# A change to a kernel

A Trainium2 kernel in raw Bass for eight cores. Each change is traced through the code before it is run; then its result is given, and at the end why.

## The inputs

From the reference program:

~~~python
D_MODEL = 1024
BATCH = 1
SEQ = 512
DEPTH = 2
Q_BLOCK = 128
SB_HEADS = 8
SB_HEAD_DIM = 64
MLA_HEADS = 8
MLA_NOPE_DIM = 64
MLA_ROPE_DIM = 32
MLA_V_DIM = 64
MLA_Q_RANK = 768
MLA_KV_RANK = 256
ROPE_THETA = 10000.0
CONV_WIDTH = D_MODEL
CONV_K = 3
D_FF = 2816
LN_EPS = 1e-5
RMS_EPS = 1e-6
DEEPNORM_ALPHA = (2 * DEPTH) ** 0.25
DEEPNORM_BETA = (8 * DEPTH) ** -0.25
N_EVEN = (DEPTH + 1) // 2
N_ODD = DEPTH // 2
SB_WIDTH = SB_HEADS * SB_HEAD_DIM
MLA_WIDTH = MLA_HEADS * MLA_V_DIM
MIX_IN_SPLITS = (SB_WIDTH, 2 * SB_WIDTH, 3 * SB_WIDTH,
                 3 * SB_WIDTH + MLA_Q_RANK, 3 * SB_WIDTH + MLA_Q_RANK + MLA_KV_RANK)
MIX_IN_WIDTH = 3 * SB_WIDTH + MLA_Q_RANK + MLA_KV_RANK + MLA_ROPE_DIM
kernel_name = "hybrid_stickbreak_mla_shortconv_macaron"
_drawn_inputs = setup_inputs
def setup_inputs(seed: int = 0) -> dict:
    key = jax.random.key(seed)
    ks = jax.random.split(key, 16)
    n = lambda k, shape: jax.random.normal(k, shape, jnp.float32)
    mix_out_in = SB_WIDTH + MLA_WIDTH
    return {
        "x": n(ks[0], (BATCH, SEQ, D_MODEL)),
        "ln_g": 1.0 + 0.02 * n(ks[1], (DEPTH, 3, D_MODEL)),
        "ln_b": 0.02 * n(ks[2], (DEPTH, 3, D_MODEL)),
        "ffn_w_gate": _dense(ks[3], (DEPTH, 2, D_MODEL, D_FF), D_MODEL),
        "ffn_w_up": _dense(ks[4], (DEPTH, 2, D_MODEL, D_FF), D_MODEL),
        "ffn_w_down": _dense(ks[5], (DEPTH, 2, D_FF, D_MODEL), D_FF, DEEPNORM_BETA),
        "mix_w_in": _dense(ks[6], (N_EVEN, D_MODEL, MIX_IN_WIDTH), D_MODEL),
        "mla_q_norm_g": 1.0 + 0.02 * n(ks[7], (N_EVEN, MLA_Q_RANK)),
        "mla_w_uq": _dense(ks[8], (N_EVEN, MLA_Q_RANK, MLA_HEADS * (MLA_NOPE_DIM + MLA_ROPE_DIM)), MLA_Q_RANK),
        "mla_kv_norm_g": 1.0 + 0.02 * n(ks[9], (N_EVEN, MLA_KV_RANK)),
        "mla_w_ukv": _dense(ks[10], (N_EVEN, MLA_KV_RANK, MLA_HEADS * (MLA_NOPE_DIM + MLA_V_DIM)), MLA_KV_RANK),
        "mix_w_out": _dense(ks[11], (N_EVEN, mix_out_in, D_MODEL), mix_out_in, DEEPNORM_BETA),
        "conv_w_in": _dense(ks[12], (N_ODD, D_MODEL, 3 * CONV_WIDTH), D_MODEL),
        "conv_w": _dense(ks[13], (N_ODD, CONV_K, CONV_WIDTH), CONV_K),
        "conv_w_out": _dense(ks[14], (N_ODD, CONV_WIDTH, D_MODEL), CONV_WIDTH, DEEPNORM_BETA),
    }
def setup_inputs(seed=0):
    import zlib
    import numpy as np
    out = dict(_drawn_inputs(seed))
    spreads = {}
    factors = {'mla_q_norm_g': 8.0, 'mla_kv_norm_g': 8.0}
    for name, (base, spread) in spreads.items():
        noise = np.random.default_rng([zlib.crc32(name.encode()), seed]).standard_normal(out[name].shape)
        drawn = base * np.exp(spread * noise) if base else spread * noise
        out[name] = __import__('jax').numpy.asarray(drawn.astype(out[name].dtype))
    for name, factor in factors.items():
        out[name] = (out[name] * factor).astype(out[name].dtype)
    return out
~~~

## The kernel

This version passes the check below. Parts that the changes do not touch are left out, as marked.

~~~python
from contextlib import ExitStack
import numpy as np
import concourse.bass as bass
from concourse import mybir
F32 = mybir.dt.float32
F32R = mybir.dt.float32r
ALU = mybir.AluOpType
ACT = mybir.ActivationFunctionType
AX = mybir.AxisListType
CORES = 8
P = 128
S = 512
D = 1024
F = 2816
KT = D // P
TT = S // P
FT = F // P
HALF = D // 2
OWN = S // CORES
HALO = 2
R = OWN + HALO
UNIT = 2048
SLOTS = 3
CHUNK = 256
CHUNKS = F // CHUNK
# ... lines 26 to 28 left out
SPLIT_STAGE = 4
LN_EPS = 1e-5
RMS_EPS = 1e-6
SB_W = 512
# ... lines 33 to 35 left out
ROT = ROPE // 2
MQ = HD + ROPE
Q_RANK = 768
QK = Q_RANK // P
KV_RANK = 256
KVK = KV_RANK // P
CKV = KV_RANK + ROPE
# ... lines 43 to 48 stand in the diff
U_GATE_UP, U_DOWN = 0, 2 * CHUNKS
U_CQ = 3 * CHUNKS
U_QSB = U_CQ + 4
U_CKV = U_QSB + 2
U_UQ = U_CKV + 2
U_KSB = U_UQ + 3
U_UKV = U_KSB + 2
# ... lines 56 to 59 left out
U_CONV = U_FFN3 + 3 * CHUNKS
U_COUT = U_CONV + 12
U_FFN4 = U_COUT + 4
# ... lines 63 to 66 left out
for _u in range(U_CKV, U_UQ):
    WIDTH[_u] = 4 * CKV
STAGE_LAST = (U_CQ - 1, U_FFN2 - 1, U_FFN3 - 1, U_CONV - 1, U_FFN4 - 1, UNITS - 1)
BLOCKS = 5
MORE = 9
BLOCK0, MORE0 = SLOTS, SLOTS + BLOCKS
# ... lines 73 to 84 stand in the diff
    slot += [block[PRE_SPLIT[u][0]] for u in sorted(PRE_SPLIT)]
    slot += [0, 1, block[4], 2, 0, 1, block[1], block[4], 2, 0, 1, more[6], more[4], 2, block[2], more[8], 0, 1, more[6],
             block[3], more[0], more[1], block[4], more[2], more[3], more[4], 2, block[0], more[5], block[2], more[7],
             block[1]]
    def by_age(slots):
        return sorted(slots, key=lambda s: max(u for u in range(len(slot)) if slot[u] == s))
    ring, start = by_age(range(FREED0)), len(slot)
    while len(slot) < U_COUT:
# ... lines 93 to 95 left out
    while len(slot) < UNITS:
        s = min(free, key=lambda n: (free[n], n))
        free[s] = len(slot) + 0.5
        slot.append(s)
    return slot, [slot[1:u + 1].count(slot[u]) for u in range(UNITS)]
RAW_SLOT, RAW_FILL = raw_slots()
def w_before(u):
# ... lines 103 to 109 stand in the diff
C_IDENT = 0
C_HALO_FIRST = P
C_MIXER = C_HALO_FIRST + R + -(P + R) % 8
C_TRI, C_ONES, C_OWN_ROWS, C_REST_COLS, C_TRI_OWN = (C_MIXER + P * n for n in range(5))
C_KEEP = C_MIXER + 5 * P
C_PEN = C_KEEP + TT * R
# ... lines 116 to 122 left out
K4 = KT // 2
# ... lines 124 to 145 left out
def build_trunk(nc, x, stream, ln_first, ln_rows, q_norm_g, kv_norm_g, taps_in, consts, out):
    with ExitStack() as ctx:
        at = [16512]
        def place(name, shape, dt, offset=None):
            size = int(np.prod(shape[1:])) * 4
            if offset is None:
                offset = at[0]
                at[0] += size + -size % 32
            return nc.alloc_sbuf_tensor_at(name, shape, dt, offset=offset)
        def sem(name):
            return ctx.enter_context(nc.semaphore(name))
# ... lines 157 to 170 left out
        taps = place("taps", [P, 3, KT], F32)
# ... lines 172 to 187 left out
        xT = place("xT", [P, TT, 2, KT, P], F32R)
        xn = place("xn", [P, TT, D], F32)
        h = place("h", [P, FT, S], F32)
        left_at = at[0]
        h_up = place("h_up", [P, 2, S], F32, left_at)
        more_left_at = left_at + 8448
        tail_at = more_left_at + 4 * UNIT
        KB = 1024
        left_hi = [place(f"left_hi{n}", [P, 2, S], F32R, left_at + at_n) for n, at_n in enumerate((14 * KB, 0))]
        left_lo = [place(f"left_lo{n}", [P, 2, S], F32R, left_at + at_n) for n, at_n in enumerate((18 * KB, 4 * KB))]
        block_at_x = {"B11": z0, "B21": z0 + 8 * KB, "T1": z0 + 16 * KB, "T2": z0 + 24 * KB, "B22": z0 + 32 * KB,
                      "T3": z0 + 40 * KB, "B12": z0 + 84 * KB, "T4": left_at + 4 * KB}
        xb_hi = {b: place(f"{b}_hi", [P, K4, TOK], F32R, o) for b, o in block_at_x.items()}
        xb_lo = {b: place(f"{b}_lo", [P, K4, TOK], F32R, o + 4 * KB) for b, o in block_at_x.items()}
        xb_full = {b: place(f"{b}_full", [P, K4, TOK], F32, block_at_x[b] + 4 * KB) for b in ("T1", "T2", "T3", "T4")}
        xb_full.update({b: place(f"{b}_full", [P, K4, TOK], F32, o) for b, o in (("B11", z0 + 76 * KB),
                                                                              ("B21", z0 + 80 * KB))})
        down0_hi = place("down0_hi", [P, UNIT], F32R, z0)
        down0_lo = place("down0_lo", [P, UNIT], F32R, z0 + 8 * KB)
        pre_hi = {u: place(f"pre_hi{u}", [P, UNIT], F32R, z0 + 52 * KB + 8 * KB * b[1]) for u, b in PRE_SPLIT.items()}
        pre_lo = {u: place(f"pre_lo{u}", [P, UNIT], F32R, z0 + 52 * KB + 8 * KB * b[0]) for u, b in PRE_SPLIT.items()}
        spare_at = z0 + 36 * KB
        cq_nat = place("cq_nat", [P, Q_RANK], F32, spare_at)
        qsb_nat = place("qsb_nat", [P, SB_W], F32, spare_at + 3 * KB)
        q_nat = place("q_nat", [P, HEADS, MQ], F32, spare_at + 5 * KB)
        rot = [place(f"rot{n}", [P, HEADS * ROT], F32, spare_at + 8 * KB + 512 * n) for n in range(4)]
        qT_sb = place("qT_sb", [P, GROUP, PW], F32, spare_at + 10 * KB)
        block_at = z0 + 52 * KB
        kT_sb = place("kT_sb", [P, GROUP, S], F32, block_at)
        v_sb = place("v_sb", [P, TT, SB_W], F32, block_at + 8 * KB)
        kT_mla = place("kT_mla", [P, HEADS, S], F32, block_at + 16 * KB)
        v_mla = place("v_mla", [P, TT, SB_W], F32, block_at + 32 * KB)
        qT_mla = place("qT_mla", [P, HEADS, R], F32, spare_at + 12 * KB + 64)
        ckv_nat = place("ckv_nat", [P, TT, CKV], F32, tail_at)
        ckvT_hi = place("ckvT_hi", [P, KVK, S], F32R, gb_at)
        ckvT_lo = place("ckvT_lo", [P, KVK, S], F32R, gb_at + 4 * KB)
        sticks = [place(f"stick{g}", [P, TT, GW], F32, at_g) for g, at_g in enumerate((tail_at, left_at + 4224))]
        sbw = sticks
        prob = [place(f"prob{n}", [P, S], F32, at_n) for n, at_n in
                enumerate((tail_at, tail_at + 2 * KB, tail_at + 4 * KB, spare_at + 8 * KB))]
        pT = [place(f"pT{n}", [P, TT, PAIR, R], F32, left_at + 4224 + 2112 * n) for n in range(2)]
        more_at = [z0 + 8 * KB * n for n in range(4)] + [spare_at, spare_at + 8 * KB, more_left_at, cst_at + 4 * C_MIXER,
                                                       gb_at]
        xo_hi = place("xo_hi", [P, KT, R], F32R, left_at)
        xo_lo = place("xo_lo", [P, KT, R], F32R, left_at + 2112)
        mixT_hi = place("mixT_hi", [P, KT, R], F32R, left_at)
        mixT_lo = place("mixT_lo", [P, KT, R], F32R, left_at + 2112)
        hT_hi = [place(f"hT_hi{n}", [P, 2, R], F32R, left_at + 4224 + 544 * n) for n in range(2)]
        hT_lo = [place(f"hT_lo{n}", [P, 2, R], F32R, left_at + 5312 + 544 * n) for n in range(2)]
        cqT_hi = place("cqT_hi", [P, QK, R], F32R, left_at + 10624)
        cqT_lo = place("cqT_lo", [P, QK, R], F32R, left_at + 12224)
        h_nat = [place(f"h_nat{n}", [P, CHUNK], F32, tail_at + KB * n) for n in range(2)]
        g_nat = place("g_nat", [P, CHUNK], F32, tail_at + 2 * KB)
# ... lines 241 to 248 stand in the diff
        raw += [place(f"raw_block{n}", [P, UNIT], F32, block_at + 8 * KB * n) for n in range(BLOCKS)]
        raw += [place(f"raw_more{n}", [P, UNIT], F32, more_at[n]) for n in range(MORE)]
        raw += [place(f"raw_freed{n}", [P, UNIT], F32, w_at + 8 * KB * (n % 2 * SLOTS + n // 2)) for n in range(2 * SLOTS)]
        ps = ctx.enter_context(nc.psum_tensor("ps", [P, 8, 512], F32))
        ps_flat = ps[:].rearrange("p b n -> p (b n)")
        ident = cst[:, C_IDENT:C_IDENT + P]
# ... lines 255 to 258 left out
        halo_first = cst[0:R, C_HALO_FIRST:C_HALO_FIRST + R]
# ... lines 260 to 278 left out
        unit_done = sem("unit_done")
# ... lines 280 to 291 left out
        xT_hi_done = sem("xT_hi_done")
        xT_ready = sem("xT_ready")
# ... lines 294 to 348 left out
        pT_copied = sem("pT_copied")
        mla_pv_done = sem("mla_pv_done")
        mix_hi_done = sem("mix_hi_done")
        mix_ready = sem("mix_ready")
        g_done = sem("g_done")
        ho_done = sem("ho_done")
# ... lines 355 to 360 stand in the diff
        ub_turned = sem("ub_turned")
        def done(u):
            if u in STAGE_LAST:
                n = STAGE_LAST.index(u)
                return y_done, 2 * TT + 2 * n
            return unit_done, u + 1 - sum(last < u for last in STAGE_LAST)
        def lo_done(u):
            if u in PRE_SPLIT:
                return pre_lo_done, sorted(PRE_SPLIT).index(u) + 1
            return w_lo_done, in_order(u)
        def hi_done(u):
            if u in PRE_SPLIT:
                return pre_hi_done, sorted(PRE_SPLIT).index(u) + 1
            return w_hi_done, in_order(u)
        def split_places(u):
            if u in PRE_SPLIT:
                return pre_hi[u], pre_lo[u]
            return (down0_hi, down0_lo) if u == U_DOWN else (w_hi[u % SLOTS], w_lo[u % SLOTS])
# ... lines 379 to 387 left out
        TURN_BANK = 6
# ... lines 389 to 391 left out
        MLA_S_BANKS, MLA_T_BANKS, MLA_PV_BANKS = (0, 1), (6, 7), (2, 3)
        SB_PV_BANKS = (0, 1)
        CONV_TURN_BANKS = ((3, 6), (7, 0))
        ROWS = {1: R, 2: R, 3: R, 4: OWN, 5: OWN}
        block = ctx.enter_context(nc.Block())
        @block.sync
        def _(sp):
            room = {U_OUT: done(U_UQ + 2), U_OUT + 1: (q_turned, 1), U_OUT + 3: (s_done, GROUP), U_FFN2: done(U_UKV), U_CQ + 3: (left_ready, 3), U_QSB: (left_ready, 7), U_CKV + 1: (left_ready, 11),
                    U_KSB: done(U_CQ + 3),
                    U_FFN2 + 4: (s_done, HEADS), U_FFN2 + 5: (vsb_done, 1), U_FFN2 + 6: (vsb_done, 2), U_FFN2 + 7: (mla_pv_done, GROUP),
                    U_FFN2 + 8: (vsb_done, 3), U_FFN2 + 9: done(U_VSB + 1), U_FFN2 + 12: (z_done, 2), U_FFN2 + 13: (z_done, 2),
                    U_FFN2 + 15: (logw_ready, 2), U_FFN2 + 16: (sb_pv_done, 2)}
            def load_unit(u):
# ... lines 405 to 411 stand in the diff
                    sp.wait_ge(*room[u])
                if u == UNITS - 1:
                    for cut, part in zip(FIRST_CUTS, last_in):
                        sp.dma_start(raw[s][:, cut], stream[u, :, cut]).then_inc(part, 16)
                else:
                    sp.dma_start(raw[s][:, 0:WIDTH[u]], stream[u, :, 0:WIDTH[u]]).then_inc(raw_full[s], 16)
            def load_x(t):
                sp.dma_start(xn[:, t, :], x[t * P:(t + 1) * P, :]).then_inc(x_in[t], 16)
            sp.dma_start(ident, consts[:, C_IDENT:C_IDENT + P]).then_inc(ident_in, 16)
            for half, (cut, part) in enumerate(zip(FIRST_CUTS, first_in)):
                for t in (2 * half, 2 * half + 1):
                    load_x(t)
                sp.dma_start(raw[0][:, cut], stream[0, :, cut]).then_inc(part, 16)
            load_unit(1)
            load_unit(2)
            sp.dma_start(cst[:, P:C_COLS], consts[:, P:C_COLS]).then_inc(consts_in, 16)
            sp.dma_start(taps[:], taps_in).then_inc(consts_in, 16)
            for u in range(SLOTS, UNITS):
                if u == U_DOWN + 2:
                    sp.wait_ge(product_done, products(U_DOWN - 1, D_P3))
                    for t in range(TT):
                        load_x(t)
                if u not in PRE_SPLIT:
# ... lines 435 to 437 left out
            sp.wait_ge(x_done, TT + 2 * OWN_STAGES)
            for half in range(2):
                sp.dma_start(out[:, half * HALF:(half + 1) * HALF],
                             xn[half * OWN:(half + 1) * OWN, 0, 0:HALF]).then_inc(out_stored, 16)
            sp.wait_ge(out_stored, 32)
        @block.tensor
        def _(pe):
# ... lines 445 to 448 left out
            def own_product(bank, n, left, right, first, last):
                return product3(ps[0:R, bank, 0:n], left, right, first, last)
            def own_half(half, bank, n, left, right, first, last):
                rows_h = slice(half * OWN, (half + 1) * OWN)
                return pe.matmul(ps[rows_h, bank, 0:n], left, right, start=first, stop=last,
                                 tile_position=(0, half * OWN), skip_group_check=True)
            def wait_raw(u, parts):
                pe.wait_ge(raw_full[RAW_SLOT[u]], 16 * RAW_FILL[u])
                return raw[RAW_SLOT[u]][:].rearrange("p (k n) -> p k n", k=parts)
            def wait_unit(u):
                pe.wait_ge(*lo_done(u))
            def turn_tile(m, t):
                for kt in range(KT):
                    mm = pe.transpose(ps[:, 2 * t + kt // 4, (kt % 4) * P:(kt % 4 + 1) * P],
                                      xn[:, t, kt * P:(kt + 1) * P], ident)
                    if kt % 4 == 3:
                        mm.then_inc(turned, 1)
            def place_gains(k):
                pe.wait_ge(pick_ready, k)
                if k < SPLIT_STAGE:
# ... lines 469 to 475 left out
            def turn_own(k):
# ... lines 477 to 479 left out
                for kt in range(KT):
# ... lines 481 to 484 left out
                    mm = pe.transpose(ps[:, TURN_BANK + kt // 4, (kt % 4) * n:(kt % 4 + 1) * n],
                                      xn[0:n, 0, kt * P:(kt + 1) * P], ident[0:n, 0:n])
                    if kt % 4 == 3:
                        mm.then_inc(turned, 1)
            def turn_split(k):
# ... lines 490 to 492 left out
                for kt in range(KT // 2):
                    mm = pe.transpose(ps[:, TURN_BANK, kt * P:(kt + 1) * P], xn[:, 0, kt * P:(kt + 1) * P], ident)
# ... lines 495 to 504 left out
            def plain_quarter(u, f, k):
                bank = (1, 5)[u] + 2 * f
                dst = ps[:, bank, k * TOK:(k + 1) * TOK]
                for j in range(2):
                    b = 2 * f + j
                    if u == 0 and k == 0:
                        if f == 0:
                            pe.wait_ge(a_lo_done, j + 1)
                            pe.wait_ge(xb_ready, 3 + j)
                        elif j == 0:
                            pe.wait_ge(w_lo_done, 1)
                    elif u == 0 and f == 0:
                        pe.wait_ge(xb_ready, 7 + j)
# ... lines 518 to 527 stand in the diff
            turn_first(3)
            pe.wait_ge(xb_copied, 4)
            plain_quarter(0, 1, 0)
            plain_quarter(0, 0, 1)
            plain_quarter(0, 1, 1).then_inc(unit_done, 1)
            pe.wait_ge(t_made, 3)
# ... lines 534 to 537 left out
            mm.then_inc(unit_done, 1)
            def product4(u):
# ... lines 540 to 542 left out
                block_product(ps[:, product_banks(u)[2], 0:TOK], left7_hi[u % 2][:, H_A22, :, :],
                              a_lo[u % SLOTS][:, A22, :, :], "T4", False, True).then_inc(unit_done, 1)
            for u in range(FIRST_STRASSEN, U_DOWN):
# ... lines 546 to 563 left out
            product4(U_DOWN - 1)
            def project_down(u, t, half, f, first, last):
                j = u - U_DOWN
# ... lines 567 to 570 left out
            for u in range(U_DOWN, U_CQ - 2):
                wait_unit(u)
                pe.wait_ge(left_ready, u - U_DOWN + 1)
                order = [(t, half) for t in (2, 3, 0, 1) for half in range(2)]
                if u == U_DOWN:
                    order.sort(key=lambda th: th[1])
                for n, (t, half) in enumerate(order):
                    if u == U_DOWN and n % TT == 0:
                        pe.wait_ge(corner_done, corners(U_DOWN - 2 + half, C_21))
                    for f in range(2):
                        mm = project_down(u, t, half, f, u == U_DOWN and f == 0, False)
                mm.then_inc(unit_done, 1)
# ... lines 583 to 589 left out
            def finish_tile(t):
                for half in range(2):
                    for u in (U_CQ - 2, U_CQ - 1) if t else (U_CQ - 1,):
                        for f in range(2):
                            mm = project_down(u, t, half, f, False, u == U_CQ - 1 and f == 1)
                        if u == U_CQ - 2 and (t, half) == (TT - 1, 1):
                            mm.then_inc(unit_done, 1)
# ... lines 597 to 608 left out
            def rank_units(u0, n_units, left, between=None):
                kts = 2 * n_units
                for u in range(u0, u0 + n_units):
                    wait_unit(u)
                    hi, lo = words(u, 2)
                    for k in range(2):
                        kt = 2 * (u - u0) + k
                        for bank, cut in ((0, slice(0, 512)), (1, slice(512, Q_RANK))):
                            mm = own_product(bank, cut.stop - cut.start, left(kt), (hi[:, k, cut], lo[:, k, cut]),
                                             kt == 0, kt == kts - 1)
                    mm.then_inc(unit_done, 1)
                    if between and u == u0 + 1:
                        between()
            def wide_units(u0, bank, left, between=None, halves_ready=None):
                for u in (u0, u0 + 1):
                    if u > u0 and between:
# ... lines 625 to 632 left out
                    mm.then_inc(unit_done, 1)
# ... lines 634 to 643 left out
            pe.wait_ge(xT_ready, 2)
            rank_units(U_CQ, 4, own_left, lambda: turn_next(2))
            pe.wait_ge(xT_ready, 4)
            wide_units(U_QSB, 2, own_left, lambda: turn_next(3))
            for u in (U_CKV, U_CKV + 1):
# ... lines 649 to 652 left out
                for t in range(TT):
                    if u == U_CKV:
                        pe.wait_ge(xT_ready, 6 if t < 2 else 8)
# ... lines 656 to 660 left out
                mm.then_inc(unit_done, 1)
            pe.wait_ge(cqT_ready, 1)
            rank_units(U_UQ, 3, lambda kt: (cqT_hi[:, kt, :], cqT_lo[:, kt, :]))
            def keys(m, n):
# ... lines 665 to 670 left out
                if m == GROUP - 1:
                    mm.then_inc(unit_done, 1)
                elif n == 1:
                    mm.then_inc(ksb_done, 1)
            def values(t, n):
# ... lines 676 to 683 left out
                if t == TT - 1:
                    mm.then_inc(unit_done, 1)
# ... lines 686 to 696 left out
            def latent_values(t):
# ... lines 698 to 703 left out
                mm.then_inc(mv_done if t < TT - 1 else unit_done, 1)
# ... lines 705 to 817 left out
            def out_unit(n):
# ... lines 819 to 829 left out
                if n < 3:
                    mm.then_inc(unit_done, 1)
# ... lines 832 to 857 left out
            def own_ready(k, half):
                pe.wait_ge(xT_ready, 2 * TT + 2 * (k - 2) + half + 1)
# ... lines 860 to 862 left out
            def own_ffn(k, base, nth):
# ... lines 864 to 867 left out
                def gate_up(u, i, k0):
# ... lines 869 to 874 left out
                    mm.then_inc(unit_done, 1)
                def turn_hidden(i):
                    pe.wait_ge(ho_done, CHUNKS * nth + i + 1)
                    for f in range(2):
                        mm = pe.transpose(ps[:, 2 + i % 2, f * rows_n:(f + 1) * rows_n],
                                          h_nat[i % 2][0:rows_n, f * P:(f + 1) * P], ident[0:rows_n, 0:rows_n])
                    mm.then_inc(ho_turned, 1)
                def down(i):
# ... lines 883 to 893 left out
                    if not last:
                        mm.then_inc(unit_done, 1)
# ... lines 896 to 910 left out
            def last_ffn():
                a, b, d = ffn_units(U_FFN4)
                def gate_up(u, i, k0):
                    w = wait_raw(u, 4)
                    for q in range(4):
                        kt = k0 + q
                        for n in range(2):
                            mm = own_half(n, i % 2, CHUNK, xo_own[:, kt, :], w[:, q, n * CHUNK:(n + 1) * CHUNK],
                                          kt == 0, kt == KT - 1)
                    mm.then_inc(unit_done, 1)
                def turn_hidden(i):
                    pe.wait_ge(ho_done, 2 * CHUNKS + i + 1)
                    for f in range(2):
                        mm = pe.transpose(ps[:, 2 + i % 2, f * OWN:(f + 1) * OWN],
                                          h_nat[i % 2][0:OWN, f * P:(f + 1) * P], ident[0:OWN, 0:OWN])
                    mm.then_inc(ho_turned, 1)
                def down(i):
# ... lines 928 to 934 left out
                    for f in range(2):
                        if last:
                            pe.wait_ge(last_in[f], 16)
                        for half in range(2):
                            mm = own_half(half, Y_BANKS[5][half], HALF, hT_own[i % 2][:, f, :],
# ... lines 940 to 942 left out
                    if not last:
                        mm.then_inc(unit_done, 1)
# ... lines 945 to 968 left out
            def conv_out(u):
                w, last = wait_raw(u, 2), u == U_FFN4 - 1
                for k in range(2):
                    kt = 2 * (u - U_COUT) + k
                    for half in range(2):
                        mm = own_half(half, Y_BANKS[4][half], HALF, mix_own[:, kt, :],
                                      w[:, k, half * HALF:(half + 1) * HALF], kt == 0, kt == KT - 1)
                        if kt == KT - 1:
# ... lines 977 to 1000 stand in the diff
            conv_out(U_COUT + 3)
            turn_split(4)
            last_ffn()
        @block.scalar
        def _(act):
            steps = [0]
            def step(inst):
# ... lines 1008 to 1014 stand in the diff
                if W_BEFORE[u] is not None:
                    act.wait_ge(*done(W_BEFORE[u]))
                if u in PRE_SPLIT:
                    act.wait_ge(left_ready, 2 * PRE_SPLIT[u][1] + 3)
                act.activation(split_places(u)[0][:, 0:WIDTH[u]], raw[s][:, 0:WIDTH[u]],
                               ACT.Copy).then_inc(hi_done(u)[0], 1)
            def turn_hi(m, t):
                for half in range(2):
                    act.wait_ge(turned, 2 * m + half + 1)
                    act.activation(xT[:, t, 0, 4 * half:4 * half + 4, :],
                                   ps[:, 2 * t + half, :].rearrange("p (k n) -> p k n", k=4),
                                   ACT.Copy).then_inc(xT_hi_done, 1)
            def turn_own_hi(k):
                for half in range(2):
                    act.wait_ge(turned, 4 * TT + 2 * (k - 1) + half + 1)
                    act.activation(xo_hi[:, 4 * half:4 * half + 4, :],
                                   ps[:, TURN_BANK + half, 0:4 * ROWS[k]].rearrange("p (k n) -> p k n", k=4),
                                   ACT.Copy).then_inc(xT_hi_done, 1)
            def move_high():
                act.activation(xn[OWN:P, 0, 0:HALF], xn[0:OWN, 0, HALF:D], ACT.Copy).then_inc(high_moved, 1)
            def swap_stats(k):
                act.wait_ge(half_stats, k - SPLIT_STAGE + 1)
                act.activation(stats[OWN:P, 1, :], stats[0:OWN, 0, :], ACT.Copy).then_inc(stats_swapped, 1)
            def turn_split_copy(k):
                act.wait_ge(turned, 4 * TT + 2 * k)
                for half in range(2):
                    act.activation(xo_own[:, 4 * half:4 * half + 4, :],
                                   ps[:, TURN_BANK, :].rearrange("p (k h n) -> p h k n", k=4, h=2)[:, half, :, :],
                                   ACT.Copy).then_inc(xT_ready, 1)
            def left_high(j):
                act.wait_ge(h_done, FT if j == 1 else 2 * j + 2)
                if j >= 2:
                    act.wait_ge(*done(U_DOWN + j - 2))
                act.activation(left_hi[j % 2][:], h[:, 2 * j:2 * j + 2, :], ACT.Copy).then_inc(left_hi_done, 1)
            def first_block_hi(t, half):
# ... lines 1050 to 1052 left out
                act.activation(xb_hi[block][:, :, cut], ps[:, 2 * t + half, :].rearrange("p (k n) -> p k n", k=K4),
                               ACT.Copy).then_inc(xb_hi_done, 1)
            def first_block_copy(t, half):
                act.wait_ge(xb_ready, 2 * t + half + 1)
                block = ("B11", "B21")[half] if t < 2 else "T3"
                act.activation(xb_full[block][:, :, t % 2 * P:(t % 2 + 1) * P],
                               ps[:, 2 * t + half, :].rearrange("p (k n) -> p k n", k=K4),
                               ACT.Copy).then_inc(xb_copied, 1)
            def blocks_hi(u, dst, src, signal):
                act.activation(left7_hi[u % 2][:, dst, :, :], blocks4(u)[:, src, :, :], ACT.Copy).then_inc(signal, 1)
# ... lines 1063 to 1084 left out
            for n, block in enumerate(("T1", "T3", "T2", "T4")):
                act.wait_ge(t_made, n + 1)
                act.activation(xb_hi[block][:], xb_full[block][:], ACT.Copy).then_inc(xb_hi_done, 1)
            def a_high(u):
                act.wait_ge(raw_full[RAW_SLOT[u]], 16 * RAW_FILL[u])
                act.wait_ge(*(done(u - 2) if u - 2 < FIRST_STRASSEN else (product_done, products(u - 2, D_P2))))
                blocks_hi(u, slice(H_A11, H_A12 + 1), slice(A11, A12 + 1), a_hi_done)
            def rest_high(u):
                act.wait_ge(*done(u - 2))
                blocks_hi(u, slice(H_A22, H_A22 + 1), slice(A22, A22 + 1), a_hi_done)
                act.wait_ge(sums_ready, u - FIRST_STRASSEN + 1)
                act.activation(left7_hi[u % 2][:, H_S1:H_S4 + 1, :, :], sums[u % 2][:], ACT.Copy).then_inc(w_hi_done, 1)
            def keep_part(u, f, k, n):
                act.wait_ge(product_done, products(u, n))
                act.activation(tile_of(u, f)[:, k * TOK:(k + 1) * TOK], ps[:, product_banks(u)[0], 0:TOK],
                               ACT.Copy).then_inc(part_kept, 1)
            act.wait_ge(*done(0))
# ... lines 1102 to 1104 left out
            for u in range(FIRST_STRASSEN, U_DOWN):
                if u < U_DOWN - 1:
# ... lines 1107 to 1139 left out
            act.wait_ge(*done(U_QSB - 1))
# ... lines 1141 to 1144 left out
            act.wait_ge(*done(U_CKV - 1))
            act.activation(qsb_nat[0:R, :], ps[0:R, 2, :], ACT.Copy, scale=HD ** -0.5).then_inc(qsb_copied, 1)
            split_hi(U_UQ)
            act.wait_ge(cq_turned, 1)
            act.activation(cqT_hi[:], ps[:, 3, 0:QK * R].rearrange("p (k n) -> p k n", k=QK),
                           ACT.Copy).then_inc(cqT_hi_done, 1)
            split_hi(U_UQ + 1)
            split_hi(U_UQ + 2)
            act.wait_ge(*done(U_UQ - 1))
# ... lines 1154 to 1158 left out
            act.wait_ge(*done(U_KSB - 1))
            act.activation(q_nat[0:R, :, 0:HD], ps[0:R, 0, :].rearrange("p (h n) -> p h n", h=HEADS),
                           ACT.Copy).then_inc(qn_copied, 1)
            split_hi(U_UKV)
            act.wait_ge(ckv_turned, 1)
            act.activation(ckvT_hi[:], ps[:, 4:4 + KVK, :], ACT.Copy).then_inc(ckvT_hi_done, 1)
            act.activation(kT_mla[HD:MQ, :, :], ps[HD:MQ, 6, :].unsqueeze(1).broadcast_to([ROPE, HEADS, S]),
                           ACT.Copy).then_inc(kr_placed, 1)
            def keys_copy(m):
                act.wait_ge(ksb_done, m + 1)
                act.activation(kT_sb[:, m, :], ps[:, KSB_BANKS[m], :], ACT.Copy).then_inc(ksb_act, 1)
            def latent_keys_copy(m):
                act.wait_ge(kn_done, m + 1)
                for a in range(2):
                    act.activation(kT_mla[0:HD, 2 * m + a, :], ps[HD * a:HD * a + HD, UKV_BANKS[m % 2], :],
                                   ACT.Copy).then_inc(kn_act, 1)
            def latent_values_copy(t):
                act.wait_ge(mv_done, t + 1)
                act.activation(v_mla[:, t, :], ps[:, UKV_BANKS[t % 2], :], ACT.Copy).then_inc(mv_act, 1)
            def values_copy(t):
                act.wait_ge(vsb_done, t + 1)
                act.activation(v_sb[:, t, :], ps[:, VSB_BANKS[t % 2], :], ACT.Copy).then_inc(vsb_act, 1)
# ... lines 1181 to 1185 left out
            def mla_turned_copy(n):
# ... lines 1187 to 1189 left out
                act.activation(pT[n // PAIR % 2][:, :, n % PAIR, :],
                               ps[:, MLA_T_BANKS[n % 2], 0:TT * R].rearrange("p (t q) -> p t q", t=TT),
                               ACT.Copy).then_inc(pT_copied, 1)
            def mix_high(rows_g, tiles, src):
                act.activation(mixT_hi[rows_g, tiles, :], src, ACT.Copy).then_inc(mix_hi_done, 1)
            def mla_mix_high(b):
                act.wait_ge(mla_pv_done, PAIR * (b + 1))
                for a in range(2):
                    rows_a = slice(HD * a, HD * a + HD)
                    src = ps[rows_a, MLA_PV_BANKS[b], 0:GW].rearrange("p (j a q) -> p j a q", j=PAIR, a=2)
                    mix_high(rows_a, slice(GROUP + PAIR * b, GROUP + PAIR * (b + 1)), src[:, :, a, :])
            def sb_mix_high(g):
                act.wait_ge(sb_pv_done, g + 1)
                for a in range(2):
                    rows_a = slice(HD * a, HD * a + HD)
                    src = ps[rows_a, SB_PV_BANKS[g], 0:GW].rearrange("p (j a q) -> p j a q", j=PAIR, a=2)
                    mix_high(rows_a, slice(PAIR * g, PAIR * (g + 1)), src[:, :, a, :])
            act.preload_act_table_set("natural_log_exp_and_others")
            def softplus(g):
                z = ps[:, 4 * g:4 * g + 4, 0:GW]
# ... lines 1210 to 1259 left out
            def own_ffn(k, base, nth):
                a, b, d = ffn_units(base)
                rows_n = ROWS[k]
                def hidden_hi(i):
                    act.wait_ge(ho_turned, CHUNKS * nth + i + 1)
                    act.activation(hT_hi[i % 2][:], ps[:, 2 + i % 2, 0:2 * rows_n].rearrange("p (f q) -> p f q", f=2),
                                   ACT.Copy).then_inc(hT_hi_done, 1)
                def silu(i):
                    act.wait_ge(*done(b[i]))
# ... lines 1269 to 1275 left out
                    if 1 <= i < CHUNKS - 1:
                        split_hi(d[i - 1] + SLOTS)
                hidden_hi(CHUNKS - 1)
                split_hi(d[CHUNKS - 2] + SLOTS)
                split_hi(d[CHUNKS - 1] + SLOTS)
            turn_own_hi(1)
            own_ffn(2, U_FFN2, 0)
            turn_own_hi(2)
            own_ffn(3, U_FFN3, 1)
            turn_own_hi(3)
            move_high()
            for j in range(2):
# ... lines 1288 to 1293 stand in the diff
                act.activation(c_nat[0:R, :], ps[0:R, 0, :], ACT.Copy).then_inc(c_copied, 1)
                split_hi(u + 2 + SLOTS)
                split_hi(u + 3 + SLOTS)
                split_hi(u + 4 + SLOTS)
# ... lines 1298 to 1304 stand in the diff
            for i in range(CHUNKS):
                b = ffn_units(U_FFN4)[1]
                act.wait_ge(*done(b[i]))
                act.activation(g_nat[OWN:P, :], ps[0:OWN, i % 2, 0:CHUNK], ACT.Silu).then_inc(g_done, 1)
            swap_stats(5)
        @block.vector
        def _(dve):
            steps = [0]
            def step(inst):
                inst.then_inc(dve_step, 1)
                steps[0] += 1
# ... lines 1316 to 1322 stand in the diff
                hi, lo = split_places(u)
                dve.tensor_tensor(lo[:, cut], raw[RAW_SLOT[u]][:, cut], hi[:, cut],
                                  ALU.subtract).then_inc(lo_done(u)[0], 1)
            def turn_lo(t):
                for half in range(2):
                    dve.wait_ge(xT_hi_done, 2 * t + half + 1)
                    k4 = slice(4 * half, 4 * half + 4)
                    dve.tensor_tensor(xT[:, t, 1, k4, :],
                                      ps[:, 2 * t + half, :].rearrange("p (k n) -> p k n", k=4),
                                      xT[:, t, 0, k4, :], ALU.subtract).then_inc(xT_ready, 1)
            def turn_own_lo(k, u):
                for half in range(2):
                    dve.wait_ge(xT_hi_done, 2 * TT + 2 * (k - 1) + half + 1)
                    k4 = slice(4 * half, 4 * half + 4)
                    dve.tensor_tensor(xo_lo[:, k4, :],
                                      ps[:, TURN_BANK + half, 0:4 * ROWS[k]].rearrange("p (k n) -> p k n", k=4),
                                      xo_hi[:, k4, :], ALU.subtract).then_inc(xT_ready, 1)
# ... lines 1340 to 1343 left out
            def norm_stats(n, rows_n, t, banks, scale, stage):
                rows_ = slice(0, rows_n)
                y0 = 2 * t if stage == 0 else 2 * TT + 2 * (stage - 1)
                for half, cut in enumerate(halves()):
# ... lines 1348 to 1358 left out
            def close_own(k, scale):
                rows_ = slice(0, ROWS[k])
                norm_stats(TT + k - 1, ROWS[k], 0, Y_BANKS[k], scale, k)
                for half, cut in enumerate(halves()):
# ... lines 1363 to 1367 left out
                for half, cut in enumerate(halves()):
# ... lines 1369 to 1372 left out
            def close_split(k, scale):
                xs = xn[:, 0, 0:HALF]
                placed = 4 * (SPLIT_STAGE - 1) + 2 * (k - SPLIT_STAGE)
# ... lines 1376 to 1380 left out
                dve.wait_ge(half_stats, k - SPLIT_STAGE + 1)
                step(dve.tensor_copy(stats[0:OWN, 1, :], stats[OWN:P, 0, :]))
                settle()
                dve.wait_ge(stats_swapped, k - SPLIT_STAGE + 1)
# ... lines 1385 to 1405 left out
            def blocks_lo(u, dst, src, signal):
                dve.tensor_tensor(a_lo[u % SLOTS][:, dst, :, :], blocks4(u)[:, dst, :, :], left7_hi[u % 2][:, src, :, :],
# ... lines 1408 to 1488 left out
            def corner21(u):
                dve.wait_ge(*done(u))
# ... lines 1491 to 1501 left out
            dve.wait_ge(*done(1))
# ... lines 1503 to 1583 left out
            for a in range(2):
                rows_a = slice(HD * a, HD * a + HD)
                dve.tensor_copy(qT_sb[rows_a, :, a * R:(a + 1) * R],
                                ps[rows_a, 2, 0:GW].rearrange("p (m q) -> p m q", m=GROUP)).then_inc(qsb_ready, 1)
# ... lines 1588 to 1591 left out
            def rotate(x1, x2, cos, sin, out1, out2, scratch, ready):
# ... lines 1593 to 1600 left out
                dve.tensor_tensor(out2, c, d, ALU.add).then_inc(ready, 1)
# ... lines 1602 to 1613 left out
            dve.wait_ge(*done(U_KSB - 1))
# ... lines 1615 to 1624 left out
            def keys_copy(m):
                dve.wait_ge(*((ksb_done, m + 1) if m < GROUP - 1 else done(U_KSB + 1)))
# ... lines 1627 to 1632 left out
            def latent_values_copy(t):
                dve.wait_ge(*((mv_done, t + 1) if t < TT - 1 else done(U_UKV)))
                dve.tensor_copy(v_mla[:, t, :], ps[:, UKV_BANKS[t % 2], :]).then_inc(mv_dve, 1)
            def values_copy(t):
                dve.wait_ge(*((vsb_done, t + 1) if t < TT - 1 else done(U_VSB + 1)))
# ... lines 1638 to 1657 left out
            def mla_mix_low(b):
                for a in range(2):
                    rows_a = slice(HD * a, HD * a + HD)
                    src = ps[rows_a, MLA_PV_BANKS[b], 0:GW].rearrange("p (j a q) -> p j a q", j=PAIR, a=2)
                    mix_low(PAIR * b + a, rows_a, slice(GROUP + PAIR * b, GROUP + PAIR * (b + 1)), src[:, :, a, :])
            def sb_mix_low(g):
                for a in range(2):
                    rows_a = slice(HD * a, HD * a + HD)
                    src = ps[rows_a, SB_PV_BANKS[g], 0:GW].rearrange("p (j a q) -> p j a q", j=PAIR, a=2)
# ... lines 1667 to 1683 left out
            dve.tensor_copy(qT_mla[0:MQ, :, :].rearrange("p (b h) q -> p b h q", b=2),
                            ps[0:MQ, 0:2, 0:GW].rearrange("p b (h q) -> p b h q", h=GROUP)).then_inc(qT_ready, 1)
# ... lines 1686 to 1745 left out
            def last_ffn():
                def turned_copy(i):
                    dve.wait_ge(ho_turned, 2 * CHUNKS + i + 1)
                    dve.tensor_copy(hT_own[i % 2][:], ps[:, 2 + i % 2, 0:2 * OWN].rearrange("p (f q) -> p f q",
                                                                                          f=2)).then_inc(hT_ready, 1)
                for i in range(CHUNKS):
# ... lines 1752 to 1754 left out
                    dve.tensor_tensor(h_nat[i % 2][0:OWN, :], g_nat[OWN:P, :], ps[OWN:P, i % 2, 0:CHUNK],
# ... lines 1756 to 1764 left out
            turn_own_lo(3, U_CONV + 1)
            split_lo(U_CONV + 2)
            def conv_half(j):
                u_bank, b_bank = CONV_TURN_BANKS[j]
                u = ps[:, u_bank, 0:GW].rearrange("p (m q) -> p m q", m=GROUP)
                dve.wait_ge(ub_turned, 2 * j + 1)
                dve.wait_ge(u_done, 2)
                if j == 1:
                    dve.wait_ge(mix_ready, 8 + 1)
                def tap(n, dst):
                    w = taps[:, n, GROUP * j:GROUP * (j + 1)].unsqueeze(2).broadcast_to([P, GROUP, OWN])
                    step(dve.tensor_tensor(dst[:], u[:, :, n:n + OWN], w, ALU.mult))
                    settle()
                tap(0, conv_acc)
                for n in range(1, 3):
# ... lines 1780 to 1788 stand in the diff
                split_lo(u + SLOTS)
                split_lo(u + 1 + SLOTS)
                split_lo(u + 2 + SLOTS)
                dve.wait_ge(c_copied, j + 1)
                dve.wait_ge(*done(u + 3))
                if j == 1:
                    dve.wait_ge(ub_turned, 1)
                dve.tensor_tensor(u_nat[0:R, :], c_nat[0:R, :], ps[0:R, 1, :], ALU.mult).then_inc(u_done, 1)
# ... lines 1797 to 1805 left out
        def _(pool):
            pool.memset(half_neg[:], -0.5).then_inc(pool_ready, 1)
            pool.wait_ge(*done(0))
# ... lines 1809 to 1811 left out
            def pick_rows(k):
                if k > 1:
                    pool.wait_ge(gains_placed, 4 * (k - 1) if k <= SPLIT_STAGE else 4 * (SPLIT_STAGE - 1) + 2)
                if k < SPLIT_STAGE:
                    inst = pool.tensor_copy(pick[:], ident[:, 4 * (k - 1):4 * k].unsqueeze(2).broadcast_to([P, 4, R]))
                else:
                    rows_ = ident[0:GAIN_ROWS, 4 * (k - 1):4 * k]
                    inst = pool.tensor_copy(pick_split[:].rearrange("p c (h n) -> p c h n", h=2),
                                            rows_.rearrange("p (h c) -> p c h", c=2).unsqueeze(3).broadcast_to([GAIN_ROWS, 2, 2, OWN]))
# ... lines 1821 to 1831 left out
            for n, (rows_n, cols) in enumerate(((R, slice(0, 1)), (P, slice(1, 1 + TT)))):
# ... lines 1833 to 1844 left out
            for k in range(1, OWN_STAGES + 1):
                pick_rows(k)
                root(TT + k - 1, ROWS[k] if k < SPLIT_STAGE else P)
def tokens(core):
    place = core * OWN + np.concatenate([np.arange(OWN), np.arange(-HALO, 0), np.arange(OWN, S - HALO)])
    return place % S
def shape_constants(core):
    token, query = tokens(core), core * OWN + np.concatenate([np.arange(OWN), np.arange(-HALO, 0)])
# ... lines 1853 to 1859 left out
    order = np.arange(P) + np.where(np.arange(P) < OWN, 2 * S, np.where(np.arange(P) < R, S, 0))
# ... lines 1861 to 1869 left out
    c[0:OWN, C_HALO_FIRST + HALO:C_HALO_FIRST + R] = np.eye(OWN)
    c[OWN:R, C_HALO_FIRST:C_HALO_FIRST + HALO] = 0.0 if core == 0 else np.eye(HALO)
    return c
def weight_stream(w):
# ... lines 1874 to 1880 left out
    gate, up, down = w["ffn_w_gate"], w["ffn_w_up"], w["ffn_w_down"]
# ... lines 1882 to 1936 left out
    for core in range(CORES):
# ... lines 1938 to 1947 left out
~~~

## The check

Each version is built for the chip and then run in the instruction-level simulator with its race detector on. The run must end, and the outputs must be finite and agree with the reference within bounds. A version can fail by a data race, a semaphore race, a deadlock, NaN or inf, wrong values, a read of memory that it has not written, or a refusal by the build. The simulator fills memory that was never written with NaN and refuses most reads of bytes that still belong to an earlier tile.

## Change 1, to the kernel above

~~~diff
--- before.py
+++ after.py
@@ -43,6 +43,7 @@
 MLA_SCALE = float(MQ) ** -0.5
 GROUP = HEADS // 2
 GW = GROUP * R
+GATE = SB_W // 2
 PAIR = 2
 PW = PAIR * R
 MASKED = -1e30
@@ -73,12 +74,13 @@
 FREED0 = SLOTS + BLOCKS + MORE
 RAW_SLOTS = FREED0 + 2 * SLOTS
 U_BLOCKS = U_CQ + SLOTS
+GATE_UNITS = [U_CONV + 6 * j + 4 + n for j in range(2) for n in range(2)]
 PRE_SPLIT = {U_CQ + 3: (0, 1), U_QSB: (2, 3)}
 LOAD_EARLY = {U_DOWN + 7: U_CQ + 3, U_DOWN + 9: U_QSB}
 def in_order(u):
-    return u + 1 - sum(v < u for v in PRE_SPLIT)
+    return u + 1 - sum(v < u for v in PRE_SPLIT) - sum(v < u for v in GATE_UNITS)
 def split_last(w):
-    return max(u for u in range(U_COUT) if u % SLOTS == w)
+    return max(u for u in range(U_COUT) if u % SLOTS == w and u not in GATE_UNITS)
 def raw_slots():
     block, more = range(BLOCK0, MORE0), range(MORE0, FREED0)
     slot = [u % SLOTS for u in range(U_BLOCKS)]
@@ -103,7 +105,7 @@
     if u <= U_DOWN or u in PRE_SPLIT:
         return None
     v = u - SLOTS
-    while v in PRE_SPLIT:
+    while v in PRE_SPLIT or v in GATE_UNITS:
         v -= SLOTS
     return max(v, U_DOWN - 1)
 W_BEFORE = [w_before(u) for u in range(U_COUT)]
@@ -241,8 +243,9 @@
         u_nat = place("u_nat", [P, SB_W], F32, tail_at)
         c_nat = place("c_nat", [P, SB_W], F32, tail_at + 2 * KB)
         conv_tap = place("conv_tap", [P, GROUP, OWN], F32, tail_at + 2 * KB)
-        b_nat = place("b_nat", [P, SB_W], F32, tail_at + 4 * KB)
+        b_nat = place("b_nat", [P, GATE], F32, tail_at + 4 * KB)
         conv_acc = place("conv_acc", [P, GROUP, OWN], F32, tail_at + 6 * KB)
+        xb_own = place("xb_own", [P, KT, OWN], F32, left_at + 6400)
         xo_own = place("xo_own", [P, KT, OWN], F32, left_at)
         mix_own = place("mix_own", [P, KT, OWN], F32, left_at + 4224)
         hT_own = [place(f"hT_own{n}", [P, 2, OWN], F32, left_at + 4224 + 512 * n) for n in range(2)]
@@ -355,6 +358,7 @@
         ho_turned = sem("ho_turned")
         hT_hi_done = sem("hT_hi_done")
         hT_ready = sem("hT_ready")
+        xb_copied_own = sem("xb_copied_own")
         c_copied = sem("c_copied")
         b_copied = sem("b_copied")
         u_done = sem("u_done")
@@ -405,7 +409,8 @@
                 s = RAW_SLOT[u]
                 before = [v for v in range(u) if RAW_SLOT[v] == s]
                 if before:
-                    sp.wait_ge(*(lo_done(before[-1]) if U_DOWN <= before[-1] < U_COUT else done(before[-1])))
+                    v = before[-1]
+                    sp.wait_ge(*(lo_done(v) if U_DOWN <= v < U_COUT and v not in GATE_UNITS else done(v)))
                 elif s >= FREED0:
                     sp.wait_ge(*done(split_last((s - FREED0) // 2)))
                 if u in room:
@@ -518,10 +523,14 @@
                     mm = block_product(dst, left7_hi[u][:, b, :, :], a_lo[u][:, b, :, :], ("B11", "B21", "B12", "B22")[2 * k + j],
                                        j == 0, j == 1)
                 return mm
-            for _ in range(14):
-                pe.matmul(ps[:, 7, 0:P], ident, ident, start=True, stop=True)
+            def warm(n):
+                for _ in range(n):
+                    pe.matmul(ps[:, 7, 0:P], ident, ident, start=True, stop=True)
+            warm(14)
             turn_first(0)
+            warm(3)
             turn_first(1)
+            warm(5)
             turn_first(2)
             pe.wait_ge(xb_copied, 2)
             plain_quarter(0, 0, 0)
@@ -977,24 +986,43 @@
                             mm.then_inc(y_done, 1)
                 if not last:
                     mm.then_inc(unit_done, 1)
-            def turn_conv(src, ready, bank, j):
-                pe.wait_ge(ready, j + 1)
+            def turn_u(j):
+                pe.wait_ge(u_done, j + 1)
                 for m in range(GROUP):
-                    mm = pe.matmul(ps[:, bank, m * R:(m + 1) * R], src[0:R, m * P:(m + 1) * P], halo_first,
-                                   start=True, stop=True)
+                    mm = pe.matmul(ps[:, CONV_TURN_BANKS[j][0], m * R:(m + 1) * R], u_nat[0:R, m * P:(m + 1) * P],
+                                   halo_first, start=True, stop=True)
                 mm.then_inc(ub_turned, 1)
+            def turn_gate(j):
+                pe.wait_ge(b_copied, j + 1)
+                for c in range(2):
+                    mm = pe.transpose(ps[:, CONV_TURN_BANKS[j][1], c * P:(c + 1) * P], b_nat[:, c * P:(c + 1) * P], ident)
+                mm.then_inc(ub_turned, 1)
+            def gate_units(u0):
+                for u in (u0, u0 + 1):
+                    w = wait_raw(u, 4)
+                    for k in range(4):
+                        kt = 4 * (u - u0) + k
+                        for half in range(2):
+                            mm = own_half(half, 2, GATE, xb_own[:, kt, :], w[:, k, half * GATE:(half + 1) * GATE],
+                                          kt == 0, kt == KT - 1)
+                    mm.then_inc(unit_done, 1)
             for j in range(2):
-                for n, read in enumerate((c_copied, u_done, b_copied)):
+                for n, read in enumerate((c_copied, u_done)):
                     if j == 1:
                         pe.wait_ge(read, 1)
                     wide_units(U_CONV + 6 * j + 2 * n, n, xo_left, None,
                                (lambda half: own_ready(4, half)) if j == n == 0 else None)
                     if j == 1 and n == 0:
-                        turn_conv(b_nat, b_copied, CONV_TURN_BANKS[0][1], 0)
-                turn_conv(u_nat, u_done, CONV_TURN_BANKS[j][0], j)
+                        turn_gate(0)
+                if j == 0:
+                    pe.wait_ge(xb_copied_own, 2)
+                else:
+                    pe.wait_ge(b_copied, 1)
+                gate_units(U_CONV + 6 * j + 4)
+                turn_u(j)
             pe.wait_ge(mix_ready, 8 + 1)
             conv_out(U_COUT)
-            turn_conv(b_nat, b_copied, CONV_TURN_BANKS[1][1], 1)
+            turn_gate(1)
             conv_out(U_COUT + 1)
             pe.wait_ge(mix_ready, 8 + 2)
             conv_out(U_COUT + 2)
@@ -1008,7 +1036,7 @@
                 inst.then_inc(act_step, 1)
                 steps[0] += 1
             def split_hi(u):
-                if u >= U_COUT:
+                if u >= U_COUT or u in GATE_UNITS:
                     return
                 s = RAW_SLOT[u]
                 act.wait_ge(raw_full[s], 16 * RAW_FILL[u])
@@ -1288,6 +1316,12 @@
                 u = U_CONV + 6 * j
                 split_hi(u + SLOTS)
                 split_hi(u + 1 + SLOTS)
+                if j == 0:
+                    for half in range(2):
+                        act.wait_ge(xT_ready, 2 * TT + 2 * (SPLIT_STAGE - 2) + half + 1)
+                        act.activation(xb_own[:, 4 * half:4 * half + 4, :],
+                                       ps[:, TURN_BANK + half, 0:4 * R].rearrange("p (k n) -> p k n", k=4)[:, :, 0:OWN],
+                                       ACT.Copy).then_inc(xb_copied_own, 1)
                 act.wait_ge(*done(u + 1))
                 if j == 1:
                     act.wait_ge(u_done, 1)
@@ -1298,7 +1332,7 @@
                 if j == 1:
                     act.wait_ge(ub_turned, 2)
                 act.wait_ge(*done(u + 5))
-                act.activation(b_nat[0:R, :], ps[0:R, 2, :], ACT.Copy).then_inc(b_copied, 1)
+                act.activation(b_nat[:], ps[:, 2, 0:GATE], ACT.Copy).then_inc(b_copied, 1)
                 split_hi(u + 5 + SLOTS)
             swap_stats(4)
             turn_split_copy(4)
@@ -1316,7 +1350,7 @@
             def settle():
                 dve.wait_ge(dve_step, steps[0])
             def split_lo(u):
-                if u >= U_COUT:
+                if u >= U_COUT or u in GATE_UNITS:
                     return
                 dve.wait_ge(*hi_done(u))
                 cut = slice(0, WIDTH[u])
@@ -1780,9 +1814,10 @@
                     tap(n, conv_tap)
                     step(dve.tensor_tensor(conv_acc[:], conv_acc[:], conv_tap[:], ALU.add))
                     settle()
-                gate = ps[:, b_bank, 0:GW].rearrange("p (m q) -> p m q", m=GROUP)[:, :, HALO:R]
+                gate = ps[:, b_bank, 0:2 * P].rearrange("p (c h q) -> p h c q", c=2, h=2)
                 dve.wait_ge(ub_turned, 2 * j + 2)
-                dve.tensor_tensor(mix_own[:, GROUP * j:GROUP * (j + 1), :], conv_acc[:], gate,
+                dve.tensor_tensor(mix_own[:, GROUP * j:GROUP * (j + 1), :].rearrange("p (h c) q -> p h c q", h=2),
+                                  conv_acc[:].rearrange("p (h c) q -> p h c q", h=2), gate,
                                   ALU.mult).then_inc(mix_ready, 1)
             for j in range(2):
                 u = U_CONV + 6 * j
~~~

### Trace

1. Hunks, in order.
 - `GATE` = 256.
 - `GATE_UNITS`: `U_CONV`+4, +5, +10, +11. `in_order`, `split_last` and `w_before` skip them.
 - `b_nat` shrinks to [128, 256]; new `xb_own` at `left_at + 6400`; new semaphore `xb_copied_own`.
 - The `load_unit` recycle wait changes for gate units.
 - `warm` adds 3 and 5 matmuls into bank 7.
 - PE: `gate_units` (bank 2) replaces the third wide projection; `turn_u` and `turn_gate` replace `turn_conv`.
 - ACT: `split_hi` skips gate units; two copies of banks 6 and 7 go to `xb_own`; the `b_nat` copy covers 128 partitions.
 - DVE: `split_lo` skips; the gate multiply gets a permuted view.

2. Space. `xb_own` holds 8*64*4 = 2048 bytes, so it occupies `left_at` + 6400..8448. Below it, `hT_lo[1]` starts at 5312 + 544 = 5856 and holds 2*66*4 = 528 bytes, ending at 6384. `mix_own` is 4224..6272, and `xo_lo` ends at 4224. Above it, `more_left_at = left_at + 8448` begins exactly where `xb_own` ends. `pT` and `sticks[1]` cover these bytes, but they belong to the attention stage. ACT writes `xb_own` after `xT_ready` reaches 13, which needs the third own turn, two feed-forward stages later. No overlap is live.

3. Unit numbers. `U_CONV` itself depends on constants not printed, so it is called c here. Gate units are c+4, c+5, c+10, c+11; `U_COUT` = c+12. Split slots repeat with period 3. `w_before(c+7)`: c+4 is a gate, so c+1. `w_before(c+8)`: c+5 gives c+2. `w_before(c+6)` = c+3, `w_before(c+9)` = c+6. Gate units never write `w_hi` or `w_lo`, so the previous occupant of c+7's slot really is c+1, and `act.wait_ge(*done(W_BEFORE[u]))` covers it.

4. Could the split counters slip? The DVE increments `w_lo_done` once per unskipped unit outside `PRE_SPLIT`, with `split_lo` returning for gates. For c+6, two gates lie below it, so `in_order` falls by two, matching two missing increments. `hi_done` uses the same function and ACT skips the same units. PE calls `wait_raw`, not `wait_unit`, for gates. The counts agree.

5. Raw slot reuse. A gate unit's raw bytes are now read by PE, not ACT/DVE. The load waits on `done(v)` when `v` is in `GATE_UNITS`, and `gate_units` attaches `mm.then_inc(unit_done, 1)` to the last matmul. The Trainium skill's TensorE page says matmuls complete in program order, so that increment covers all readers. Freed split slots: `split_last` gives the last three non-gate units c+7, c+8, c+9, one per slot. The load waits for `done` of that one, and nothing splits into the slot afterwards. The lines filling `free` are left out, but the wait is computed from the slot, whatever the choice.

6. Can the loader deadlock? Every wait names a `v` below the unit being loaded. The earliest reuse of a freed slot is at `U_COUT` or later, by when all units to c+11 have been issued; ACT's lookahead stops there because `split_hi` returns at `U_COUT`. No cycle appears.

7. Do the bank 6 and 7 copies race with DVE or PE? ACT waits `xT_ready >= 8 + 4 + half + 1`, which is 13 then 14. Producers: 8 from `turn_lo`, then two per `turn_own_lo(1..3)`, giving 13 and 14 from the third turn. At 13 DVE has finished bank 6 and may read bank 7 while ACT reads bank 6; different banks. At 14 bank 7 is released. ACT's own `turn_split_copy` increments come later in its stream, so they cannot meet this wait. The next printed PE writers are `turn_gate(0)` in bank 6, behind `b_copied >= 1` (issued on ACT after both copies and after `done(u + 5)`), and `turn_u(1)` in bank 7, later still. `place_gains` banks are left out and carry no verdict.

8. Deadlock around the copies. ACT first runs `split_hi(c+3)`, which waits for `done(c)`. PE runs unit c with `xo_left` and `own_ready(4, ...)`, needing, besides unit c's own split, DVE's `turn_own_lo(3, ...)`, whose input is ACT's earlier `turn_own_hi(3)`. ACT then copies, waits `done(c+1)`, and copies c. PE's units c+2, c+3 need no `xb_own`. ACT's `split_hi(c+6)` waits `done(c+3)`, reachable. PE then meets `xb_copied_own >= 2`, already produced. The chain is free.

9. Bank 2. For j = 0 the old lo wait is gone. Among the earlier readers of bank 2 are those of the hidden turns (ACT and DVE) of the preceding stage; the gain placement's banks are left out. `xb_copied_own >= 2` follows `xT_ready` 14, from a DVE instruction behind them, and ACT's copies are behind its `hidden_hi`. For j = 1, `pe.wait_ge(b_copied, 1)` orders the rewrite after ACT's read of bank 2. Each half starts its group on partitions 0..63 or 64..127, disjoint quadrants, so one `start` does not clear the other's bits.

10. `b_nat` and counters. `ub_turned` runs u0 = 1, gate0 = 2, u1 = 3, gate1 = 4. ACT rewrites `b_nat` after `ub_turned >= 2`, so gate 0's transposes have read it. DVE waits 2j+1 and 2j+2, matching. `turn_gate(1)` writes bank 0 behind `b_copied >= 2`, which follows ACT's second `c_nat` copy out of bank 0.

11. Layout as a question: does the permutation restore tiles? Partition half h of `b_nat` carries columns 256h..256h+255. Transpose c puts column 256h + 128c + p at partition p, free c*128 + h*64 + q. That is tile m = 2h + c, exactly `(h c)` in `mix_own` and `conv_acc`, with `gate` viewed `p h c q`. Token order: `tokens` places the 64 own rows first, so `[:, :, 0:OWN]` drops the halo, replacing the old `HALO:R` after `halo_first`. Weights: k rows 4*(u-u0)+k with 512 columns fit the 2048-wide unit used by `wide_units`. All match.

12. Legality. `own_half` with fp32 `xb_own` and raw fp32 weights has the operand kinds of `conv_out`. Output is 256 fp32, inside a bank. The DVE multiply takes one PSUM input and three free dimensions, within the three-dimensional patterns the Trainium skill's DVE operand page gives for `s3s3d3_tt`. `b_nat[:]` is written on all 128 partitions before the full transposes read them. fp32 gate products keep precision.

13. `warm(3)` and `warm(5)` write bank 7 before `turn_first(3)`, which by `first_block_hi` is the turn using banks 6 and 7. Readers of bank 7 follow that turn's signal, and the matmuls carry no increment. Harmless.

14. Weighing: no fault followed to a failure. The riskiest new access is ACT's late read of banks 6 and 7, closed by `act.wait_ge(xT_ready, ...)` before it and by `pe.wait_ge(xb_copied_own, 2)` with `b_copied` after it. The remaining doubt is the left-out gain placement and the slot choice. The forecast is a pass.

Verdict before the run: it passes the check (chance of passing: 85 in 100).

### Result

The version passed the check.

## Why change 1 passed

A near version failed with a data race:

~~~text
PsumBankConflict: PSUM bank conflict (core 0): Activation READ(ps) and the earlier DVE READ(ps) both use PSUM bank 6, partitions 0-31, and nothing orders them: the earlier instruction is DVE instruction #573 and engine Activation is only synchronized with DVE instructions through #572.
Prior Instruction I-7621 : DVE TensorTensor wait:S[xT_hi_done]>=13 out=[dt.float32r@xo_lo_146_set:[[528, 128], [1, 264]]] in=[dt.float32@ps_set+3072:[[4096, 128], [1, 264]], dt.float32r@xo_hi_145_set:[[528, 128], [1, 264]]] op=AluOpType.subtract  update:S[xT_ready]++1
[cut]
~~~

From that version to this one:

~~~diff
--- before.py
+++ after.py
@@ -524,8 +524,12 @@
                                        j == 0, j == 1)
                 return mm
-            for _ in range(14):
-                pe.matmul(ps[:, 7, 0:P], ident, ident, start=True, stop=True)
+            def warm(n):
+                for _ in range(n):
+                    pe.matmul(ps[:, 7, 0:P], ident, ident, start=True, stop=True)
+            warm(14)
             turn_first(0)
+            warm(3)
             turn_first(1)
+            warm(5)
             turn_first(2)
             pe.wait_ge(xb_copied, 2)
@@ -1308,8 +1312,4 @@
             own_ffn(3, U_FFN3, 1)
             turn_own_hi(3)
-            for half in range(2):
-                act.activation(xb_own[:, 4 * half:4 * half + 4, :],
-                               ps[:, TURN_BANK + half, 0:4 * R].rearrange("p (k n) -> p k n", k=4)[:, :, 0:OWN],
-                               ACT.Copy).then_inc(xb_copied_own, 1)
             move_high()
             for j in range(2):
@@ -1317,4 +1317,10 @@
                 split_hi(u + SLOTS)
                 split_hi(u + 1 + SLOTS)
+                if j == 0:
+                    for half in range(2):
+                        act.wait_ge(xT_ready, 2 * TT + 2 * (SPLIT_STAGE - 2) + half + 1)
+                        act.activation(xb_own[:, 4 * half:4 * half + 4, :],
+                                       ps[:, TURN_BANK + half, 0:4 * R].rearrange("p (k n) -> p k n", k=4)[:, :, 0:OWN],
+                                       ACT.Copy).then_inc(xb_copied_own, 1)
                 act.wait_ge(*done(u + 1))
                 if j == 1:
~~~

The riskiest place is ACT's new read of banks 6 and 7 into `xb_own`. DVE's `turn_own_lo(3, U_CONV + 1)` reads the same banks, and both are released by ACT's `turn_own_hi(3)`, so without a further wait nothing orders the two readers.

The version waits `2 * TT + 2 * (SPLIT_STAGE - 2) + half + 1`, which is 13 and 14. Eight increments of `xT_ready` come from `turn_lo`, and two each from own turns 1, 2 and 3. So 13 means that DVE has finished bank 6, and 14 that it has finished bank 7.

The near version issued the copies directly after `turn_own_hi(3)`, with no such wait. Its message names the pair: an Activation read of bank 6, and a DVE TensorTensor that waits `xT_hi_done` >= 13, writes `xo_lo` and increments `xT_ready`. That is the first half of `turn_own_lo(3, ...)`.

The deciding rule stands in the message and in the Trainium skill's PSUM page: two engines may not use one bank and quadrant unordered, reads against reads included. By that page the near version could return wrong data on a chip (not run).

The added wait closes no cycle, because in the printed lines DVE's turn waits only for ACT's earlier `turn_own_hi(3)`; moving the copies below `split_hi` closes none either, because PE's unit c, whose `done(c)` that `split_hi` waits for, needs no `xb_own`. Lines 1340 to 1343 are left out, and the run ended.

The trace in hindsight. Step 7 decided it: it tied the waits 13 and 14 to the third own turn, and named the bank and the engines of the near version's race. Step 8 showed that the added wait cannot deadlock. Step 6's "Every wait names a `v`" is too wide: several printed `room` waits, such as `(q_turned, 1)`, name no unit. The change leaves them as they were, so the step's conclusion holds. 

Step 6 leans on the left-out slot-filling lines, step 11 on the left-out body of `wide_units` for the weight layout, and step 13 on the left-out body of `turn_first`. The pass settles these in the simulator, along with the doubt over the gain placement's banks in step 7; on a chip they are not run.

To carry over. When a change gives a PSUM bank and quadrant a second reading engine, check that something orders the two readers, such as the new reader's wait on the first reader's completion count for that bank; a wait only on the write that both read leaves read against read unordered.
